# A change to a kernel

A Trainium2 kernel in raw Bass. Each change is traced through the code before it is run; then its result is given, and at the end why.

## The inputs

From the reference program:

~~~python
D_MODEL = 1024
BATCH = 1
SEQ = 512
DEPTH = 2
HEAD_DIM = 64
SCALE = HEAD_DIM ** -0.5
ROPE_THETA = 10000.0
NORM_EPS = 1e-5
BAND = 128
A_HEADS = 8
A_KV_HEADS = 2
A_GROUP = A_HEADS // A_KV_HEADS
CMP_BLOCK = 32
CMP_STRIDE = 16
CMP_HIDDEN = 256
SEL_BLOCK = 64
SEL_TOPK = 16
NSA_WINDOW = 512
NSA_QBLOCK = 64
N_BRANCH = 3
B_HEADS = 8
B_KV_HEADS = 2
B_GROUP = B_HEADS // B_KV_HEADS
B_WINDOW = 128
C_HEADS = 16
C_PATTERNS = ((128, 1), (512, 4), (2048, 16))
A_Q = A_HEADS * HEAD_DIM
A_KV = A_KV_HEADS * HEAD_DIM
A_GATES = A_HEADS * N_BRANCH
B_Q = B_HEADS * HEAD_DIM
B_KV = B_KV_HEADS * HEAD_DIM
EVEN_IN = A_Q + 6 * A_KV + A_GATES + B_Q + 2 * B_KV
EVEN_MIX = A_Q + B_Q
ODD_IN = 3 * C_HEADS * HEAD_DIM
ODD_MIX = C_HEADS * HEAD_DIM
FFN_HIDDEN = -(-8 * D_MODEL // (3 * 256)) * 256
N_EVEN = (DEPTH + 1) // 2
N_ODD = DEPTH // 2
N_EVEN_2 = (DEPTH + 1) // 2
N_ODD_2 = DEPTH // 2
EPS = 1e-6
NEG_INF = -1e30
Q_BLOCK = 128
FOX_WIDTH = D_MODEL // 2
FOX_HEAD_DIM = 64
def setup_inputs(seed=0):
    out = dict(first_inputs(seed))
    for name, value in second_inputs(seed + 1).items():
        if name != "x":
            out[name + "_2"] = value
    return out
def setup_inputs(seed=0):
    import zlib
    import numpy as np
    out = dict(_drawn_inputs(seed))
    spreads = {}
    factors = {'attn_norm': 3.366,
     'cmp_pe_k': 8.0,
     'cmp_pe_v': 5.282,
     'sinks': 5.37,
     'g_mix_post_2': 2.758,
     'g_cross_pre_2': 3.58,
     'g_cross_post_2': 3.038,
     'g_ffn_pre_2': 2.822,
     'g_ffn_post_2': 4.235,
     'c_conv_b_2': 4.156,
     'c_b_a_2': 54.064,
     'c_b_i_2': 23.384}
    for name, (base, spread) in spreads.items():
        noise = np.random.default_rng([zlib.crc32(name.encode()), seed]).standard_normal(out[name].shape)
        drawn = base * np.exp(spread * noise) if base else spread * noise
        out[name] = __import__('jax').numpy.asarray(drawn.astype(out[name].dtype))
    for name, factor in factors.items():
        out[name] = (out[name] * factor).astype(out[name].dtype)
    return out
~~~

## The kernel

This version passes the check below. Parts that the changes do not touch are left out, as marked.

~~~python
from contextlib import ExitStack
import numpy as np
import concourse.bass as bass
from concourse import mybir
P = 128
D = 1024
KT = D // P
T = 512
TB = T // P
MEM = 256
MB = MEM // P
FF = 2816
# ... lines 13 to 17 left out
CT = 8
CW = CT * P
RING = 4
# ... lines 21 to 32 left out
    ("qkv", 24, 1), ("out_o", 8, 1), ("gu1", 2 * FJ, 1), ("dn1", KT, DN_CHUNKS),
    ("ab_in", 25, 1), ("ab_out", 8, 1), ("xkv0", 16, 1), ("xq0", 8, 1), ("xo0", 8, 1),
    ("gu2", 2 * FJ, 1), ("dn2", KT, DN_CHUNKS),
    ("c_u", 4, 1), ("rec", 16, 1), ("c_out", 8, 1), ("xkv1", 16, 1), ("xq1", 8, 1), ("xo1", 8, 1),
    ("gu3", 2 * FJ, 1), ("dn3", KT, DN_CHUNKS),
]
CHUNK0, BANK0 = {}, {}
_c = _g = 0
for _name, _m, _q in LINEARS:
    CHUNK0[_name], BANK0[_name] = _c, _g
    _c += _m * _q
    _g += {"rec": 28, "cmp": 0}.get(_name, _m)
N_CHUNKS = _c
TILES = {name: m for name, m, _ in LINEARS}
CMP_CHUNKS = 8
CMP_AFTER = 5
def in_e_chunk(m):
    return m + min(max(m - CMP_AFTER, 0), CMP_CHUNKS)
def cmp_chunk(q):
    return CMP_AFTER + 1 + 2 * q
REC = [("u", 4), ("u", 5), ("u", 6), ("l", 0), ("u", 7), ("l", 1), ("g", 0), ("g", 1), ("l", 2), ("l", 3),
       ("g", 2), ("g", 3), ("g", 4), ("g", 5), ("g", 6), ("g", 7)]
REC_CHUNK = {what: CHUNK0["rec"] + p for p, what in enumerate(REC)}
REC_CHUNK.update({("u", m): CHUNK0["c_u"] + m for m in range(4)})
REC_BANK = {what: BANK0["rec"] + sum(4 if kind == "l" else 1 for kind, _ in REC[:p]) for p, what in enumerate(REC)}
REC_BANK.update({("u", m): BANK0["c_u"] + m for m in range(4)})
def rec_evac(what):
    kinds = [kind for kind, _ in REC[:REC.index(what)]]
    return REC_BANK[what] + 1 - (4 * kinds.count("l") if kinds.count("l") < 4 else 0)
GAINS = ["attn0", "ffn0", "attn1", "ffn1", "final"] + [
    f"{n}{i}" for i in range(2)
    for n in ("mix_pre", "mix_post", "cross_pre", "mem", "cross_post", "ffn_pre", "ffn_post")]
SMALL, _at = {}, 0
for _name, _n in [(f"g_{n}", KT) for n in GAINS] + [
        ("sink", 8), ("pe", 32), ("w2v", 128), ("w2k", 256), ("abconv", 12), ("cconv", 32),
        ("cbias", 8), ("ba", 8), ("bi", 8), ("lam", 8), ("bf", 1)]:
    SMALL[_name] = slice(_at, _at + _n)
    _at += _n
N_SMALL = _at
SUMS = ["in_e", "gu0", "qkv", "gu1", "final", "ab_in", "mem0", "ab_out", "xq0", "xo0", "gu2", "dn2",
        "c_u", "mem1", "c_out", "xq1", "xo1", "gu3", "dn3"]
TOGETHER = {"ab_in": 3, "gu2": 3, "c_u": 3, "gu3": 3, "c_out": 3}
ROWS = ["final", "ab_in", "xo0", "gu2", "dn2", "c_u", "xo1", "gu3", "dn3"]
ADDS = {name: KT - 2 if name in ROWS else KT - 1 for name in SUMS}
class Seq:
    def __init__(self):
        self.n, self.i, self.per, self.base = 0, None, 0, 0
    def at(self, n):
        return n if self.i is None else self.i * self.per + (n - self.base)
    def next(self):
        self.n += 1
        return self.at(self.n)
    def enter(self, i, first, per):
        self.i, self.per, self.base, self.before = i, per, first * per, self.n
    def leave(self, times):
        assert self.n - self.before == self.per, (self.n - self.before, self.per)
        self.n = self.before + times * self.per
        self.i = None
def chunk_at(c, i, per):
    return c if i is None else i * per + c
def two_stacks(nc, x_in, mem_in, weights, small_in, tables_in, rope_in, cmpmask_in, sel_dram, out):
    f32, f32r = mybir.dt.float32, mybir.dt.float32r
    ALU, ACT, AX = mybir.AluOpType, mybir.ActivationFunctionType, mybir.AxisListType
    ctx = ExitStack()
    with ctx:
        def sb(name, shape, dt=f32):
            return ctx.enter_context(nc.sbuf_tensor(name, shape, dt))
        def sem(name):
            return ctx.enter_context(nc.semaphore(name))
        x = sb("x", [P, KT, T])
        w_raw = sb("w_raw", [P, RING, CW])
        w_hi = sb("w_hi", [P, RING, CW], f32r)
        w_lo = sb("w_lo", [P, RING, CW], f32r)
        xl = sb("xl", [P, KT, T], f32r)
        rope = sb("rope", [P, 2, T])
        rstd = sb("rstd", [P, T])
        with ExitStack() as over_acc:
            hid, kc_t, cmask = (over_acc.enter_context(nc.sbuf_tensor(name, shape, f32)) for name, shape in
                                (("hid", [P, 2, 2, BLK]), ("kc_t", [P, 2, 32]), ("cmask", [P, TB, 32])))
        with nc.sbuf_tensor("gate_t", [P, TB, 24], f32) as gate_t:
            pass
        acc = sb("acc", [P, T])
        tab = sb("tab", [P, T + 2 * P])
        ident = sb("ident", [P, P])
        ones = sb("ones", [P, P])
        tmpa = sb("tmpa", [P, 2, T])
        tmpb = sb("tmpb", [P, 2, T])
        small = sb("small", [P, N_SMALL])
        den = sb("den", [P, 4, 2])
        negm = sb("negm", [P, 4, 2])
        wgt = sb("wgt", [P, 4, 2])
        c4 = sb("c4", [P, 8])
        c8 = sb("c8", [P, 8])
        lp = sb("lp", [P, 4, 8])
        negsink = sb("negsink", [P, 8])
        cst = sb("cst", [P, 2, 8])
        stat = sb("stat", [P, 3, TB])
        with nc.sbuf_tensor("xh", [P, KT, T], f32r) as xh:
            pass
        y_dn = sb("y_dn", [P, KT, T])
        def place(name, shape, kib, dt=f32):
            if kib == 0:
                with nc.sbuf_tensor(name, shape, dt) as here:
                    return here
            with nc.sbuf_tensor(name + "_below", [P, int(kib * 256)], f32):
                with nc.sbuf_tensor(name, shape, dt) as here:
                    return here
        hh = place("hh", [P, FJ, T], 0, f32r)
        hl = place("hl", [P, FJ, T], 44, f32r)
        z_c = place("z_c", [P, 2, T], 0)
        v_diag = place("v_diag", [P, 2, 4, HD], 0)
        pc_t = place("pc_t", [P, 2, 2, P], 2)
        s_c = place("s_c", [P, 2, 8, 32], 4)
        z_v0 = place("z_v0", [P, 3, T], 4)
        k_r0 = place("k_r0", [P, 3, T], 10)
        q_r0 = place("q_r0", [P, 8, T], 16)
        q_p0 = place("q_p0", [P, 4, T], 32)
        v_t0 = place("v_t0", [P, 3, TB, P], 40)
        gate_f = place("gate_f", [P, T], 46)
        blk = place("blk", [P, 16, 62], 59)
        hid_t = place("hid_t", [P, 2, 256], 63)
        blk_h = place("blk_h", [P, 2, 16, BLK], 67, f32r)
        blk_l = place("blk_l", [P, 2, 16, BLK], 76, f32r)
        rot0 = place("rot0", [P, 2, 2, T], 51)
        mix_h0 = place("mix_h0", [P, 8, T], 16, f32r)
        mix_l0 = place("mix_l0", [P, TB, 8, P], 48, f32r)
        pr = place("pr", [P, 8, T], 64)
        pt = place("pt", [P, 4, T], 80)
        q_r1 = place("q_r1", [P, 8, T], 0)
        k_r1 = place("k_r1", [P, 8, T], 16)
        v_t1 = place("v_t1", [P, 8, TB, P], 32)
        mix_h1 = place("mix_h1", [P, 8, T], 0, f32r)
        mix_l1 = place("mix_l1", [P, TB, 8, P], 48, f32r)
        z_v1 = place("z_v1", [P, 8, T], 48)
        rot1 = place("rot1", [P, 2, 2, T], 69)
        q_f = place("q_f", [P, 4, T], 0)
        k_f = place("k_f", [P, 4, T], 8)
        z_vf = place("z_vf", [P, 4, T], 16)
        v_tf = place("v_tf", [P, 4, TB, P], 24)
        gated = place("gated", [P, 4, 2 + T], 32)
        conv_f = place("conv_f", [P, 4, T], 41)
        cum = place("cum", [8, T], 57)
        cum_r = place("cum_r", [P, T], 49, f32r)
        sel_r = place("sel_r", [P, 4, P], 53, f32r)
        fw = place("fw", [8, 4, T], 59)
        sel = place("sel", [P, 4, P], 59)
        q_x = place("q_x", [P, 8, T], 0)
        k_x = place("k_x", [P, 8, MEM], 16)
        v_x = place("v_x", [P, MB, D], 24)
        mem_h = place("mem_h", [P, KT, MEM], 32, f32r)
        mem_l = place("mem_l", [P, KT, MEM], 40, f32r)
        y_mid = place("y_mid", [P, KT, T], 48)
        mem = place("mem", [P, KT, MEM], 64)
        z_vx = place("z_vx", [P, 8, MEM], 72)
        rstd_m = place("rstd_m", [P, MEM], 87)
        i_l = place("i_l", [P, 8, T], 0)
        gate_r = place("gate_r", [P, 8, T], 0)
        y_l = place("y_l", [P, 8, T], 0, f32r)
        u_r = place("u_r", [P, 8, T], 16)
        y_h = place("y_h", [P, 8, T], 16, f32r)
        r_l = place("r_l", [P, 8, T], 32)
        u_h = place("u_h", [P, 8, T], 48, f32r)
        decay = place("decay", [P, 8, T], 48)
        u_l = place("u_l", [P, 8, T], 64, f32r)
        z_u = place("z_u", [P, 4, 3 + T], 80)
        ps = ctx.enter_context(nc.psum_tensor("ps", [P, 8, T], f32))
        S_BANKS, PT_BANKS, MISC = (0, 1, 2), (3, 6), 7
        NORMED_BANKS, RSTD_BANK = (4, 5), 6
        IDLE_BANK = 6
        w_in = [sem(f"w_in{s}") for s in range(RING)]
        hi_ready = sem("hi_ready")
        lo_ready = sem("lo_ready")
        chunk_done = sem("chunk_done")
        evac_done = sem("evac_done")
        const_in, small_in_sem = sem("const_in"), sem("small_in_sem")
        x_in_sem = [sem(f"x_in{j}") for j in range(KT // 2)]
        tab_in = sem("tab_in")
        mem_in_sem = sem("mem_in_sem")
        out_done = sem("out_done")
        pool_set = sem("pool_set")
        dve_self = sem("dve_self")
        act_self = sem("act_self")
        x_ready = sem("x_ready")
        xh_ready, sq_ready = sem("xh_ready"), sem("sq_ready")
        xl_ready = sem("xl_ready")
        acc_ready = sem("acc_ready")
        ss_done = sem("ss_done")
        last_sq, rows_set = sem("last_sq"), sem("rows_set")
        rows_ready, rstd_ready = sem("rows_ready"), sem("rstd_ready")
        var_done = sem("var_done")
        sd_done = sem("sd_done")
        silu_ready, prod_ready = sem("silu_ready"), sem("prod_ready")
        hh_ready, hl_ready = sem("hh_ready"), sem("hl_ready")
        swap_ready = sem("swap_ready")
        proj_ready = sem("proj_ready")
        s_ready, sm_done, p_ready = sem("s_ready"), sem("sm_done"), sem("p_ready")
        pt_ready = sem("pt_ready")
        pt_copied = [sem("pt_copied_dve"), sem("pt_copied_act")]
        o_done = sem("o_done")
        wgt_ready, pn_ready = sem("wgt_ready"), sem("pn_ready")
        vt_ready, vt_copied = sem("vt_ready"), sem("vt_copied")
        mixh_ready, mixl_ready = sem("mixh_ready"), sem("mixl_ready")
        act_in, act_out = sem("act_in"), sem("act_out")
        cmp_ps = sem("cmp_ps")
        cmp_act, cmp_turned = sem("cmp_act"), sem("cmp_turned")
        cmp_vk = sem("cmp_vk")
        blk_copied, blk_added = sem("blk_copied"), sem("blk_added")
        blk_hi, cmp_blk = sem("blk_hi"), sem("cmp_blk")
        cmp_hid = sem("cmp_hid")
        cmp_scored, cmp_masked, cmp_exped = sem("cmp_scored"), sem("cmp_masked"), sem("cmp_exped")
# ... lines 243 to 266 left out
        def tokens(t):
            return slice(t * P, (t + 1) * P)
# ... lines 269 to 288 left out
        def new_group(t, half, *more):
            return dict(name=(t, half, *more), t=t, half=half)
        def steps_layer0():
            def pair(branch, t, j):
# ... lines 293 to 297 left out
                for b, h in enumerate((j, j + 4)):
                    rows = slice(b * HD, (b + 1) * HD)
                    q = q_r0[rows, j + (4 if branch == "B" else 0), tokens(t)]
                    k = k_r0[rows, which, first * P:(t + 1) * P]
                    vals = [v_t0[:, which, kb, rows] for kb in range(first, t + 1)]
# ... lines 303 to 305 left out
                                    gate=None if branch == "B" else gate_t[:, t, at:at + 1]))
                return two
            def main(t):
                g = new_group(t, 0)
                return [step(g, pair(branch, t, j), branch == "sel", False)
                        for j in range(4) for branch in ("sel", "win")]
            def other(t):
                g = new_group(t, 1)
                return [step(g, pair("B", t, j)) for j in range(4)]
            return in_turns([(main(3), main(0)), (main(2), other(0) + other(1)),
                             (main(1), other(2) + other(3))], (4, 5))
        def steps_causal(q, k, v, halves, scale, banks, forget=False):
            def group(t, half):
                g = new_group(t, half)
                steps = []
                for i in range(4):
                    two, j = [], 4 * half + i
                    for b in range(2):
                        rows = slice(b * HD, (b + 1) * HD)
                        qk = [(q[rows, j, tokens(t)], k[rows, j, 0:(t + 1) * P])]
                        if forget:
                            qk.append((sel_r[rows, j, :], cum_r[rows, 0:(t + 1) * P]))
                        vals = [v[:, j, kb, rows] for kb in range(t + 1)]
                        two.append(unit(qk, (t + 1) * P, tab[:, T - (t + 1) * P:T], scale, [(rows, i, vals)]))
                    steps.append(step(g, two))
                return steps
            return in_turns([(group(a, half), group(b, half))
                             for a, b in ((3, 0), (2, 1)) for half in range(halves)], banks)
        def steps_memory(banks):
            def group(t, half):
                two = []
                for a in range(2):
                    h = 2 * half + a
                    qk = [(q_x[:, 2 * h + c, tokens(t)], k_x[:, 2 * h + c, :]) for c in range(2)]
                    places = [(slice(0, P), 2 * a + c,
                               [v_x[:, kb, h * 256 + c * P:h * 256 + (c + 1) * P] for kb in range(MB)])
                              for c in range(2)]
                    two.append(unit(qk, MEM, tab[:, 0:MEM], 1 / 16, places))
                return [step(new_group(t, half), two)]
            return in_turns([(group(t, 0), group(t, 1)) for t in range(TB)], banks)
        U0 = steps_layer0()
        U1 = steps_causal(q_r1, k_r1, v_t1, 2, SCALE, (4, 5, MISC))
        UF = steps_causal(q_f, k_f, v_tf, 1, SCALE, (4, 5, MISC), forget=True)
        UX = steps_memory((4, 5, MISC))
        TURN, LAG = 3, 4
        CMP_STEPS = [(3, 0), (0, 2), (2, 14), (1, 26)]
        CMP_ORDER = [t for t, _ in CMP_STEPS]
        def ended(steps, t, half):
            return [s + 1 for s, st in enumerate(steps) if st["ends"] and st["group"]["name"] == (t, half)][0]
        block = ctx.enter_context(nc.Block())
        @block.sync
        def _(sp):
            def load(c, slot, i=None):
                sp.dma_start(w_raw[:, slot, :],
                             weights[c] if i is None else
                             weights[bass.ds(c, 1)].rearrange("a p n -> p (a n)")).then_inc(w_in[slot], 16)
            def load_x(m):
                sp.dma_start(x[:, m:m + 2], x_in[:, m:m + 2]).then_inc(x_in_sem[m // 2], 16)
            load_x(0)
            load(0, 0)
            load(1, 1)
            for m in range(2, KT, 2):
                load_x(m)
            load(2, 2)
            sp.dma_start(ident[:], tables_in[:, 0:P]).then_inc(const_in, 16)
            load(3, 3)
            sp.dma_start(rope[:], rope_in).then_inc(const_in, 16)
            sp.dma_start(tab[:], tables_in[:, P:P + T + 2 * P]).then_inc(const_in, 16)
            with sp.Fori(1, N_CHUNKS // RING) as i:
                for u in range(RING):
                    sp.wait_ge(lo_ready, i * RING + (u + 1 - RING))
                    load(i * RING + u, u, i)
            for c in range(N_CHUNKS // RING * RING, N_CHUNKS):
                sp.wait_ge(lo_ready, c + 1 - RING)
                load(c, c % RING)
            for m in range(0, KT, 2):
                sp.wait_ge(x_ready, X_TOTAL - KT + m + 2)
                sp.dma_start(out[:, m:m + 2], x[:, m:m + 2]).then_inc(out_done, 16)
            sp.wait_ge(out_done, KT // 2 * 16)
        @block.gpsimd
        def _(pool):
            nc.gpsimd.memset(ones[:], 1.0).then_inc(pool_set, 1)
            def low(slot):
                nc.gpsimd.tensor_tensor(w_lo[:, slot], w_raw[:, slot], w_hi.bitcast(f32)[:, slot],
                                        ALU.subtract).then_inc(lo_ready, 1)
            def lows(a, b):
                def one(c):
                    pool.wait_ge(hi_ready, c + 1)
                    if c >= RING:
                        pool.wait_ge(chunk_done, c + 1 - RING)
                    low(c % RING)
                head = min(b, max(RING, -(-a // RING) * RING))
                whole = max(0, (b - head) // RING)
                for c in range(a, head):
                    one(c)
                if whole:
                    before = head // RING - 1
                    with pool.Fori(before, before + whole) as i:
                        for u in range(RING):
                            pool.wait_ge(hi_ready, i * RING + (u + 1 + RING))
                            pool.wait_ge(chunk_done, i * RING + (u + 1))
                            low(u)
                for c in range(head + whole * RING, b):
                    one(c)
            def sum_up(name):
                first = list(TOGETHER).index(name) * (KT - 1)
                before = sum(ADDS[n] for n in SUMS[:SUMS.index(name)])
                for m in range(1, KT - 1):
                    pool.wait_ge(sq_ready, first + m + 1)
                    if m > 1:
                        pool.wait_ge(acc_ready, before + m - 1)
                    nc.gpsimd.tensor_tensor(acc[:], acc[:], tmpa[:, m % 2], ALU.add).then_inc(acc_ready, 1)
            pairs_seen = Seq()
            def attention(steps):
                for st in steps:
                    n = pairs_seen.next() - 1
                    pool.wait_ge(wgt_ready, n + 1)
                    for a, u in enumerate(st["two"]):
                        p = pr[:, (2 * n + a) % 8, 0:u["nk"]]
                        w = wgt[:, n % 4, a:a + 1]
                        gate = ones[:, 0:1] if u["gate"] is None else u["gate"]
                        nc.gpsimd.tensor_scalar(p, p, w, gate, ALU.mult, ALU.mult).then_inc(pn_ready, 1)
            pool.wait_ge(lo_ready, FIRST_TILES)
            lows(FIRST_TILES, CHUNK0["out_e"] + LEAD)
            attention(U0)
            lows(CHUNK0["out_e"] + LEAD, CHUNK0["out_o"] + LEAD)
            attention(U1)
            lows(CHUNK0["out_o"] + LEAD, CHUNK0["ab_in"] + LEAD + 1)
            sum_up("ab_in")
            lows(CHUNK0["ab_in"] + LEAD + 1, CHUNK0["ab_out"] + LEAD)
            attention(UF)
            lows(CHUNK0["ab_out"] + LEAD, CHUNK0["xo0"] + LEAD)
            attention(UX)
            lows(CHUNK0["xo0"] + LEAD, CHUNK0["gu2"] + LEAD + 1)
            sum_up("gu2")
            lows(CHUNK0["gu2"] + LEAD + 1, CHUNK0["c_u"] + LEAD + 1)
            sum_up("c_u")
            lows(CHUNK0["c_u"] + LEAD + 1, CHUNK0["xo1"] + LEAD)
            attention(UX)
            lows(CHUNK0["xo1"] + LEAD, CHUNK0["gu3"] + LEAD + 1)
            sum_up("gu3")
            lows(CHUNK0["gu3"] + LEAD + 1, N_CHUNKS)
        @block.tensor
        def _(pe):
            xl_s, mixl, hl_s = Seq(), Seq(), Seq()
            accs, vts, pairs_seen = Seq(), Seq(), Seq()
            mts, projs, rows_s = Seq(), Seq(), Seq()
            def keep_busy(n, bank):
                for _ in range(n):
                    nc.tensor.matmul(ps[:, bank, 0:2 * P], ones[:], rope[:, 0, 0:2 * P], start=True, stop=True)
            def product(dst, slot, tile, hi, lo, first, last):
                w = slice(tile * P, (tile + 1) * P)
                nc.tensor.matmul(dst, w_hi[:, slot, w], hi, start=first, stop=False)
                nc.tensor.matmul(dst, w_hi[:, slot, w], lo, start=False, stop=False)
                return nc.tensor.matmul(dst, w_lo[:, slot, w], hi, start=False, stop=last)
            def linear(name, n_k, rhs, n=T, ready=None, after_first=None, looped=True, in_fourth=None):
                c0, g0, tiles = CHUNK0[name], BANK0[name], TILES[name]
                per_tile = -(-n_k // CT)
                def out_tile(m, i, hooks={}):
                    g = g0 + m
                    if i is not None:
                        pe.wait_ge(evac_done, i * RING + (g - 3))
                    elif g >= 4:
                        pe.wait_ge(evac_done, g - 3)
                    for k in range(n_k):
                        c = c0 + m * per_tile + k // CT
                        if k % CT == 0:
# ... lines 473 to 478 left out
                        last = product(ps[:, g % 4, 0:n], c % RING, k % CT, hi, lo, k == 0, k == n_k - 1)
                        if k % CT == CT - 1 or k == n_k - 1:
# ... lines 481 to 515 left out
                for m in range(whole * RING, tiles):
                    out_tile(m, None)
            def x_tiles(m, k):
                return xh[:, k, :], xl[:, k, :]
            def mix_tiles(hi, lo):
                return lambda m, k: (hi[:, k, :], lo[:, :, k, :])
            def x_tile_ready(k):
                pe.wait_ge(xl_ready, xl_s.next())
            def mix_tile_ready(n):
                def ready(k):
                    if k == 0:
                        keep_busy(2, IDLE_BANK)
                        pe.wait_ge(mixl_ready, n)
                return ready
            def sum_squares(n=T):
                accs.n += KT - 1
                pe.wait_ge(vt_copied, vts.n)
                pe.wait_ge(acc_ready, accs.n)
                nc.tensor.matmul(ps[:, MISC, 0:n], ones[:], acc[:, 0:n], start=True,
                                 stop=True).then_inc(ss_done, 1)
            def row_sums(between=None):
                accs.n += KT - 2
                rows_s.next()
                pe.wait_ge(vt_copied, vts.n)
                pe.wait_ge(acc_ready, accs.n)
                for t in range(TB):
                    nc.tensor.matmul(ps[:, MISC, t:t + 1], acc[:, tokens(t)], ones[:, 0:1], start=t == 0,
                                     stop=False)
                if between is not None:
                    keep_busy(2, between)
                pe.wait_ge(last_sq, rows_s.n)
                for t in range(TB):
                    last = nc.tensor.matmul(ps[:, MISC, t:t + 1], tmpa[:, 1, tokens(t)], ones[:, 0:1],
                                            start=False, stop=t == TB - 1)
                last.then_inc(ss_done, 1)
            def norm_rows(behind, wait=8):
                bank = BANK0[behind] % 4
                pe.wait_ge(evac_done, BANK0[behind] - 3)
                row_sums(bank if wait < 8 else None)
                keep_busy(2, bank)
                broadcast_rows()
                keep_busy(wait, bank)
            def broadcast_rows():
                pe.wait_ge(rows_ready, rows_s.n)
                for t in range(TB):
                    last = nc.tensor.matmul(ps[:, MISC, tokens(t)], stat[:, 2, t:t + 1].broadcast_to([P, P]),
                                            ident[:], start=True, stop=True)
                last.then_inc(rstd_ready, 1)
            def transpose_values(z, tiles, free_bank=None):
                for j in range(tiles):
                    n = vts.next()
                    if j == 4:
                        keep_busy(4, free_bank)
                    if n > 4:
                        pe.wait_ge(vt_copied, n - 4)
                    bank = 4 + (n - 1) % 4
                    for kb in range(TB):
                        last = nc.tensor.transpose(ps[:, bank, tokens(kb)], z[:, j, tokens(kb)], ident[:])
                    last.then_inc(vt_ready, 1)
            def attention(steps, hooks, last_of=None):
                s0 = pairs_seen.n
                pairs_seen.n += len(steps)
                for s in range(len(steps) + LAG):
                    if s < len(steps):
                        two = [(u, 2 * (s0 + s) + a) for a, u in enumerate(steps[s]["two"])]
                        for u, n in two:
                            if n >= 3:
                                pe.wait_ge(sm_done, n - 2)
                        parts = len(two[0][0]["qk"])
                        for c in range(parts):
                            for u, n in two:
                                q, k = u["qk"][c]
                                last = nc.tensor.matmul(ps[:, S_BANKS[n % 3], 0:u["nk"]], q, k,
                                                        start=c == 0, stop=c == parts - 1)
                                if c == parts - 1:
                                    last.then_inc(s_ready, 1)
                    if TURN <= s < len(steps) + TURN:
                        for a, u in enumerate(steps[s - TURN]["two"]):
                            n = 2 * (s0 + s - TURN) + a
                            pe.wait_ge(pn_ready, n + 1)
                            if n >= 2:
                                pe.wait_ge(pt_copied[a], n // 2)
                            for kb in range(u["nk"] // P):
                                last = nc.tensor.transpose(ps[:, PT_BANKS[a], tokens(kb)],
                                                           pr[:, n % 8, tokens(kb)], ident[:])
                            last.then_inc(pt_ready, 1)
                    if s >= LAG:
                        st, n = steps[s - LAG], 2 * (s0 + s - LAG)
                        g = st["group"]
                        if st["begins"] and mts.n + g["after"]:
                            pe.wait_ge(mixl_ready, mts.n + g["after"])
                        for a in range(2):
                            pe.wait_ge(pt_copied[a], (n + a) // 2 + 1)
                        for places in side_by_side(st["two"]):
                            blocks = len(places[0][3])
                            for kb in range(blocks):
                                for a, rows, column, values in places:
                                    last = nc.tensor.matmul(
                                        ps[rows, g["bank"], tokens(column)], values[kb],
                                        pt[:, (n + a) % 4, tokens(kb)],
                                        start=st["opens"] and kb == 0,
                                        stop=st["closes"] and kb == blocks - 1)
                        if not st["closes"] and not st["opens"]:
                            last = last_of(st)
                        last.then_inc(o_done, 1)
                    for hook in hooks.get(s, []):
                        hook()
                mts.n += 1 + max(st["group"]["number"] for st in steps)
            pe.wait_ge(pool_set, 1)
            def compress(q):
                c = cmp_chunk(q)
                kv = q // 4
                pe.wait_ge(lo_ready, c + 1)
                if q % 4 == 0:
                    pe.wait_ge(cmp_blk, kv + 1)
                dst = ps[0:BLK, 4 + kv, 0:256]
                for a in range(4):
                    k = 4 * (q % 4) + a
                    w = slice(a * 256, (a + 1) * 256)
                    nc.tensor.matmul(dst, blk_h[:, kv, k, :], w_hi[:, c % RING, w], start=k == 0, stop=False)
                    nc.tensor.matmul(dst, blk_l[:, kv, k, :], w_hi[:, c % RING, w], start=False, stop=False)
                    last = nc.tensor.matmul(dst, blk_h[:, kv, k, :], w_lo[:, c % RING, w],
                                            start=False, stop=k == 15)
                last.then_inc(chunk_done, 1)
            def turn_hidden():
                pe.wait_ge(cmp_act, 2)
                for kv in range(2):
                    for j in range(2):
                        last = nc.tensor.transpose(ps[:, 6, (2 * kv + j) * BLK:(2 * kv + j + 1) * BLK],
                                                   hid_t[0:BLK, kv, j * P:(j + 1) * P], ident[0:BLK, 0:BLK])
                last.then_inc(cmp_turned, 1)
            def second_layer():
                pe.wait_ge(cmp_hid, 1)
                for j in range(2):
                    nc.tensor.matmul(ps[:, MISC, 0:62], col("w2k", j * P, (j + 1) * P), hid[:, 0, j, 0:62],
                                     start=j == 0, stop=j == 1)
                for g in range(2):
                    for j in range(2):
                        last = nc.tensor.matmul(ps[0:31, MISC, 128 + g * HD:128 + (g + 1) * HD],
                                                hid[:, 1, j, g * 31:(g + 1) * 31],
                                                col("w2v", j * HD, (j + 1) * HD), start=j == 0, stop=j == 1)
                last.then_inc(cmp_ps, 1)
            for _ in range(14):
                nc.tensor.matmul(ps[:, IDLE_BANK, 0:P], ones[:], ones[:], start=True, stop=True)
            for m in range(FIRST_TILES):
                pe.wait_ge(hi_ready, m + 1)
                for k in range(2):
                    if m == 0:
                        x_tile_ready(k)
                    hi, lo = x_tiles(m, k)
                    w = slice(k * P, (k + 1) * P)
                    nc.tensor.matmul(ps[:, BANK0["in_e"] + m, :], w_hi[:, m, w], hi, start=k == 0, stop=False)
                    nc.tensor.matmul(ps[:, BANK0["in_e"] + m, :], w_hi[:, m, w], lo, start=False, stop=False)
            for m in range(FIRST_TILES):
                pe.wait_ge(lo_ready, m + 1)
                for k in range(2):
                    w = slice(k * P, (k + 1) * P)
                    nc.tensor.matmul(ps[:, BANK0["in_e"] + m, :], w_lo[:, m, w], xh[:, k, :], start=False,
                                     stop=False)
            for k in range(2, KT):
                x_tile_ready(k)
                for m in range(FIRST_TILES):
                    last = product(ps[:, BANK0["in_e"] + m, :], m, k, *x_tiles(m, k), False, k == KT - 1)
                    if k == KT - 1:
                        last.then_inc(chunk_done, 1)
            sum_squares()
            pe.wait_ge(const_in, CONST_DMAS * 16)
            for m in range(FIRST_TILES, 17):
# ... lines 684 to 701 left out
            for t in range(TB):
                last = nc.tensor.transpose(ps[:, 3, t * 32:t * 32 + 24], gate_f[0:24, tokens(t)],
                                           ident[0:24, 0:24])
            last.then_inc(cmp_ps, 1)
            def cmp_scores(i, t):
                def run():
# ... lines 708 to 711 left out
                    for j in range(4):
                        last = nc.tensor.matmul(ps[:, MISC, j * 64:(j + 1) * 64], q_p0[:, j, tokens(t)],
# ... lines 714 to 716 left out
            def cmp_transposes(i):
                def run():
# ... lines 719 to 723 left out
                    for g in range(2):
                        last = nc.tensor.transpose(
                            ps[:, MISC, 256 + g * P:256 + (g + 1) * P],
                            s_c[:, i % 2, 4 * g:4 * g + 4, :].rearrange("p h c -> p (h c)"), ident[:])
                    last.then_inc(cmp_flipped, 1)
                return run
            def cmp_values(st):
# ... lines 731 to 733 left out
                for a, u in enumerate(st["two"]):
                    rows, j, _ = u["places"][0]
                    last = nc.tensor.matmul(ps[rows, g["bank"], tokens(j)], v_diag[:, a, j, :],
# ... lines 737 to 768 left out
            def memory_attention(e):
# ... lines 770 to 776 left out
                for j in range(4):
# ... lines 778 to 780 left out
                    for a in range(2):
                        for kb in range(MB):
                            last = nc.tensor.transpose(
                                ps[:, bank, kb * 256 + a * P:kb * 256 + (a + 1) * P],
                                z_vx[:, 2 * j + a, tokens(kb)], ident[:])
# ... lines 786 to 880 left out
        def _(act):
# ... lines 882 to 884 left out
            def high(c, i=None, per=0):
# ... lines 886 to 891 left out
                A(w_hi[:, s], w_raw[:, s], ACT.Copy).then_inc(hi_ready, 1)
# ... lines 893 to 941 left out
            def split_mix(g, hi, pairs):
                act.wait_ge(o_done, pairs)
                A(hi[:, 4 * g["half"]:4 * g["half"] + 4, tokens(g["t"])],
                  ps[:, g["bank"], :].rearrange("p (f q) -> p f q", f=4), ACT.Copy).then_inc(mixh_ready, 1)
            def attention(steps, hooks, hi=xh):
                s0 = n_.pairs.n
                n_.pairs.n += len(steps)
                for s in range(len(steps) + LAG):
                    slot = (s0 + s) % 4
                    def exponential(a):
                        u, n = steps[s]["two"][a], 2 * (s0 + s) + a
                        p = pr[:, n % 8, 0:u["nk"] + (u["sink"] is not None)]
                        act.wait_ge(sm_done, n + 1)
                        A(p, p, ACT.Exp, scale=-1.0, bias=negm[:, slot, a:a + 1],
                          accum_out=den[:, slot, a:a + 1]).then_inc(p_ready, 1)
                    def copy_turned():
# ... lines 958 to 962 left out
                        A(pt[:, n % 4, 0:nk], ps[:, PT_BANKS[1], 0:nk], ACT.Copy).then_inc(pt_copied[1], 1)
# ... lines 964 to 1253 left out
        def _(dve):
# ... lines 1255 to 1269 left out
            def publish(m, name):
                dve.wait_ge(xh_ready, n_.xh.next())
                accumulate(m)
                V.scalar_tensor_tensor(out=xl[:, m], in0=x[:, m], scalar=gain(name, m),
                                       in1=fp(xh)[:, m], op0=ALU.mult,
                                       op1=ALU.subtract).then_inc(xl_ready, 1)
                n_.xl.next()
            def publish_from_bank(m, name):
# ... lines 1278 to 1284 left out
                V.scalar_tensor_tensor(out=xl[:, m], in0=ps[:, NORMED_BANKS[m % 2], :], scalar=gain(name, m),
                                       in1=fp(xh)[:, m], op0=ALU.mult,
                                       op1=ALU.subtract).then_inc(xl_ready, 1)
# ... lines 1288 to 1291 left out
            def publish_first(m, gname):
                dve.wait_ge(xh_ready, n_.xh.next())
                V.scalar_tensor_tensor(out=xl[:, m], in0=x[:, m], scalar=gain(gname, m),
                                       in1=fp(xh)[:, m], op0=ALU.mult,
                                       op1=ALU.subtract).then_inc(xl_ready, 1)
# ... lines 1297 to 1339 left out
            def split_mix(g, hi, lo):
                dve.wait_ge(mixh_ready, n_.mixh.next())
                rows, t = slice(4 * g["half"], 4 * g["half"] + 4), g["t"]
                dst = xl[:, rows, tokens(t)] if lo is None else lo[:, t, rows, :]
                V.tensor_tensor(dst, ps[:, g["bank"], :].rearrange("p (f q) -> p f q", f=4),
                                fp(hi)[:, rows, tokens(t)], ALU.subtract).then_inc(mixl_ready, 1)
            def attention(steps, hooks, hi=xh, lo=None):
                s0 = n_.pairs.n
                n_.pairs.n += len(steps)
                for s in range(len(steps) + LAG):
                    slot = (s0 + s) % 4
                    for a, u in enumerate(steps[s]["two"] if s < len(steps) else []):
# ... lines 1352 to 1355 left out
                        if u["sink"] is not None:
                            start = negsink[:, u["sink"]:u["sink"] + 1]
                            V.tensor_copy(pr[:, n % 8, nk:nk + 1], start)
                        dve.wait_ge(s_ready, n + 1)
                        V.tensor_tensor_reduce(out=pr[:, n % 8, 0:nk], in0=ps[:, S_BANKS[n % 3], 0:nk],
                                               in1=u["mask"], scale=-u["scale"], scalar=start, op0=ALU.add,
                                               op1=ALU.min,
                                               accum_out=negm[:, slot, a:a + 1]).then_inc(sm_done, 1)
                    if TURN <= s < len(steps) + TURN:
# ... lines 1365 to 1369 left out
                        V.tensor_copy(pt[:, n % 4, 0:nk], ps[:, PT_BANKS[0], 0:nk]).then_inc(pt_copied[0], 1)
                    if 1 <= s <= len(steps):
                        dve.wait_ge(p_ready, 2 * (s0 + s))
                        before = (slot - 1) % 4
# ... lines 1374 to 1378 left out
            def gate_up(f):
                name = f"gu{f}"
                c0, g0 = CHUNK0[name], BANK0[name]
                def pair(j, i):
# ... lines 1383 to 1396 left out
                    V.tensor_tensor(at(hl), tmpb[:, j % 2], at(fp(hh)), ALU.subtract).then_inc(hl_ready, 1)
# ... lines 1398 to 1432 left out
            def first_low(m):
                dve.wait_ge(xh_ready, n_.xh.next())
                V.scalar_tensor_tensor(out=xl[:, m], in0=x[:, m], scalar=gain("attn0", m), in1=fp(xh)[:, m],
                                       op0=ALU.mult, op1=ALU.subtract).then_inc(xl_ready, 1)
# ... lines 1437 to 1439 left out
            for c in range(FIRST_TILES):
                dve.wait_ge(hi_ready, c + 1)
                V.tensor_tensor(w_lo[:, c], w_raw[:, c], fp(w_hi)[:, c], ALU.subtract).then_inc(lo_ready, 1)
# ... lines 1443 to 1453 left out
            for m in range(17):
# ... lines 1455 to 1476 left out
                if m in (2, 4):
                    kv = m // 2 - 1
                    dve.wait_ge(blk_hi, kv + 1)
                    V.tensor_tensor(blk_l[:, kv, :, 0:62], blk[:], fp(blk_h)[:, kv, :, 0:62], ALU.subtract).then_inc(cmp_blk, 1)
# ... lines 1481 to 1497 left out
            def cmp_scores(i, t):
# ... lines 1499 to 1508 left out
                V.tensor_tensor(s_c[:, i % 2], s_c[:, i % 2], cst[:, 0].rearrange("p (h o) -> p h o", o=1)
                                .broadcast_to([P, 8, 32]), ALU.subtract).then_inc(cmp_masked, 1)
# ... lines 1511 to 1607 left out
            def publish_memory(e):
                for m in range(KT):
                    dve.wait_ge(mem_hi, n_.memh.next())
                    accumulate(m, MEM)
                    V.scalar_tensor_tensor(out=mem_l[:, m], in0=mem[:, m], scalar=gain(f"mem{e}", m),
                                           in1=fp(mem_h)[:, m], op0=ALU.mult,
                                           op1=ALU.subtract).then_inc(mem_ready, 1)
# ... lines 1615 to 1649 left out
            for m, bank in tiles("ab_in"):
# ... lines 1651 to 1661 left out
                if m == 5:
                    dve.wait_ge(act_out, n_.act_out.next())
                    for b in range(2):
                        V.tensor_tensor(cum_r[b * HD + 32:b * HD + 40], cum[:], fp(cum_r)[0:8],
                                        ALU.subtract).then_inc(cum_ready, 1)
# ... lines 1667 to 1691 left out
            def split_conv(j):
                dve.wait_ge(feat_hi, j + 1)
                V.tensor_tensor(xl[:, 4 + j], conv_f[:, j], fp(xh)[:, 4 + j], ALU.subtract).then_inc(feat_ready, 1)
# ... lines 1695 to 1721 left out
            def conv_low(m):
                dve.wait_ge(u_hi, m + 1)
                V.tensor_tensor(u_l[:, m], ps[:, 4 + m % 3, :], fp(u_h)[:, m], ALU.subtract).then_inc(proj_ready, 1)
# ... lines 1725 to 1739 left out
            def state_low(k):
                dve.wait_ge(feat_hi, 4 + k + 1)
                V.tensor_tensor(y_l[:, k], r_l[:, k], fp(y_h)[:, k], ALU.subtract).then_inc(feat_ready, 1)
# ... lines 1743 to 1838 left out
def _chunks(w):
    t = _weight_tiles(w)
    pad = -t.shape[2] % CT
# ... lines 1842 to 1844 left out
    return t.reshape(m, p, k // CT, CT * c).transpose(0, 2, 1, 3).reshape(-1, P, CW)
# ... lines 1846 to 1924 left out
~~~

## The check

Each version is built for the chip and then run in the instruction-level simulator with its race detector on. The run must end, and the outputs must be finite and agree with the reference within bounds. A version can fail by a data race, a semaphore race, a deadlock, NaN or inf, wrong values, a read of memory that it has not written, or a refusal by the build. The simulator fills memory that was never written with NaN and refuses most reads of bytes that still belong to an earlier tile.

## Change 1, to the kernel above

~~~diff
--- before.py
+++ after.py
@@ -113,6 +113,8 @@
             pass
         acc = sb("acc", [P, T])
         tab = sb("tab", [P, T + 2 * P])
+        with nc.sbuf_tensor("ident_words", [P, P], f32r) as ident_words:
+            pass
         ident = sb("ident", [P, P])
         ones = sb("ones", [P, P])
         tmpa = sb("tmpa", [P, 2, T])
@@ -157,6 +159,7 @@
         mix_h0 = place("mix_h0", [P, 8, T], 16, f32r)
         mix_l0 = place("mix_l0", [P, TB, 8, P], 48, f32r)
         pr = place("pr", [P, 8, T], 64)
+        pr_words = place("pr_words", [P, 8, T], 64, f32r)
         pt = place("pt", [P, 4, T], 80)
         q_r1 = place("q_r1", [P, 8, T], 0)
         k_r1 = place("k_r1", [P, 8, T], 16)
@@ -596,8 +599,8 @@
                             if n >= 2:
                                 pe.wait_ge(pt_copied[a], n // 2)
                             for kb in range(u["nk"] // P):
-                                last = nc.tensor.transpose(ps[:, PT_BANKS[a], tokens(kb)],
-                                                           pr[:, n % 8, tokens(kb)], ident[:])
+                                last = nc.tensor.transpose(ps[:, PT_BANKS[a], tokens(kb)].bitcast(f32r),
+                                                           pr_words[:, n % 8, tokens(kb)], ident_words[:])
                             last.then_inc(pt_ready, 1)
                     if s >= LAG:
                         st, n = steps[s - LAG], 2 * (s0 + s - LAG)
~~~

### Trace

1. The diff, hunk by hunk.
- Hunk 1: opens and at once frees an SBUF tensor `ident_words`, [128, 128] f32r, just before `ident = sb("ident", [P, P])`.
- Hunk 2: adds `pr_words`, [128, 8, 512] f32r, placed at 64 KiB, the offset of `pr`.
- Hunk 3: in the TensorE `attention`, the transposes of the probabilities read `pr_words` and `ident_words` instead of `pr` and `ident`, and write PSUM banks 3 and 6 through `.bitcast(f32r)`. No wait or increment changes.

2. Space and addresses. `ident_words` is freed by `pass`, so `ident`, of the same 512 bytes per partition, takes its bytes, as `acc` does over `hid`, `kc_t` and `cmask`. `place` frees its tensor on return, so `pr_words` covers 64 to 80 KiB above the base of `place`, byte for byte with `pr`, ending where `pt` begins. Nothing grows and no other tensor moves.

3. Ordering of the changed transposes. In U0, `s0 = 0` and `TURN = 3`. At s = 3, a = 0: n = 0, `pe.wait_ge(pn_ready, 1)`, slot 0, bank 3. At a = 1: n = 1, `pn_ready >= 2`, slot 1, bank 6. At s = 4: n = 2 and 3 also wait `pt_copied[a] >= 1`, so each bank has been copied out once. In a middle trip, s = 7: n = 8, slot 0 again, `pn_ready >= 9`, `pt_copied[0] >= 4`. The last trip, s = len(steps) + 2, has n = 2·len(steps) − 2 and −1, and needs `pn_ready` at 2·len(steps), which GpSimd reaches with two increments per step. Could the transpose read slot n % 8 early? The increment sits on the last writer, `nc.gpsimd.tensor_scalar(p, p, w, gate, ...).then_inc(pn_ready, 1)`, so the physical bytes are complete. Semaphore counts and bank turns are those of before.

4. Who writes `ident_words` under that name? The only writer of those bytes is `sp.dma_start(ident[:], tables_in[:, 0:P]).then_inc(const_in, 16)`, and TensorE waits `const_in >= CONST_DMAS * 16` before attention. The destination is `ident`, typed f32. The diff adds no instruction, so `ident_words` is never written. It is the earlier of the two tensors, and its bytes belong to `ident` from that DMA onward.

5. Who writes `pr_words` under that name? The writers of slot n are `V.tensor_tensor_reduce(out=pr[:, n % 8, 0:nk], ...)`, `A(p, p, ACT.Exp, ...)` and the GpSimd `tensor_scalar`, all on `pr`, all with f32 outputs. None names `pr_words`. Compare the other overlays: `mix_h0` is written as `A(hi[...], ...)`, and `w_hi` as `A(w_hi[:, s], w_raw[:, s], ACT.Copy)`. In every printed case an f32r tensor is written under its own name by a compute engine, then viewed the other way with `bitcast(f32)` or `fp(...)`. `pr_words` and `ident_words` break that pattern. At s = 3, n = 0, kb = 0 the transpose reads `pr_words[:, 0, 0:128]` and `ident_words[:]`, bytes owned by `pr` and `ident`. The simulator refuses most reads of bytes that still belong to another tile, so this read is likely to be stopped, and then on every schedule.

6. Are the operands legal? Both SBUF inputs are f32r and the output is viewed as f32r, so the dtypes agree. The Trainium skill, "PSUM — Partial Sum Buffer", states that a transpose writes its input dtype uncast and that PSUM writes take 4-byte dtypes; f32r is 4 bytes. Each output is 128 columns at offsets 0, 128, 256, 384 of one bank, aligned. A second question is whether the build demands that f32r operands be produced by a write of that dtype. The Trainium skill, "DMA: Bandwidth & Descriptors", treats an f32r destination as a cast, which shows the type is not a plain relabelling. Whether the build refuses an f32r operand with no f32r writer, the Trainium skill does not say. The use of separate names rather than `pr.bitcast(f32r)` leaves the build no producer under those names to inspect, so a refusal is possible but not established.

7. Readers of the banks. `V.tensor_copy(pt[:, n % 4, 0:nk], ps[:, PT_BANKS[0], 0:nk])` and the ScalarE copy of bank 6 read the same tensor `ps` as f32; their waits are in lines left out and the diff does not touch them. Any rounding by the f32r path would appear only in the final values, after step 5 is met.

8. Weighing. Ordering and space close on steps 2 and 3. A refusal by the build would come first in time but rests on unknown builder behaviour. The read of `pr_words` and `ident_words`, never written under those names, follows from printed lines and occurs on every schedule. The forecast is a refused read at the first changed transpose of U0.

Verdict before the run: it reads memory that it has not written, or goes out of bounds (chance of passing: 17 in 100).

### Result

The version read memory that it had not written, or went out of bounds.

~~~text
RuntimeError: Attempt to read data for sbuf tensor ident_words (id: 19) accessed memory that's potentially conflicting with
  - ident (line 99, 
~~~

## Trying a fix

Steps 4 and 5 found this fault. The message names `ident_words` as the tensor read and `ident` as the owner of its bytes; id 19 belongs to `ident_words`, line 99 to `ident`, where the message is cut. `pr_words` over `pr` has no writer under its name either, and gets a view of the written tensor too.

~~~diff
--- before.py
+++ after.py
@@ -114,7 +114,6 @@
         acc = sb("acc", [P, T])
         tab = sb("tab", [P, T + 2 * P])
-        with nc.sbuf_tensor("ident_words", [P, P], f32r) as ident_words:
-            pass
         ident = sb("ident", [P, P])
+        ident_words = ident.bitcast(f32r)
         ones = sb("ones", [P, P])
         tmpa = sb("tmpa", [P, 2, T])
@@ -160,5 +159,5 @@
         mix_l0 = place("mix_l0", [P, TB, 8, P], 48, f32r)
         pr = place("pr", [P, 8, T], 64)
-        pr_words = place("pr_words", [P, 8, T], 64, f32r)
+        pr_words = pr.bitcast(f32r)
         pt = place("pt", [P, 4, T], 80)
         q_r1 = place("q_r1", [P, 8, T], 0)
~~~

Both names become views of the tensors that the DMA and the softmax write, so every read finds written bytes under their owner, and waits and addresses stay as they were. The view is taken as in `w_hi.bitcast(f32)`. The risk is that the build now sees f32 writers behind f32r operands and refuses them, which the separate tensors hid. A smaller risk is a rounding of the probabilities in the transpose. Chance of passing: 60 in 100.

The patched version was refused by the build.

~~~text
DOES NOT COMPILE: [INTERNAL_ERROR] [NCC_INLA001] Unhandled exception with message: === BIR verification failed ===
Reason: Instruction output is consumed by FP32r matmult I-1597 but is not rounded to FP32r
Instruction: I-59
Opcode: DMACopy
Instruction Source: (DMACopy: I-59)Source Kernel "kernel:"File "kernel.py",line 372
Output index: 0
Argument AP:
Access Pattern: [[128,128],[1,128]]
Offset: 0
Memory Location: {ident}@SB<0,109696>(128x512)#Internal DebugInfo: <ident||[128, 128]>
[cut]
~~~

### A second try, on top of the first

The first fault is gone, but the patch fell short: the build now finds a producer that does not round. I-59 is the load at line 372, `sp.dma_start(ident[:], tables_in[:, 0:P])`; it writes `ident`, placed at 109696, as f32, and the FP32r matmult I-1597 consumes it, one of the changed transposes. The separate, unwritten tensors had hidden this. `pr_words` is likely next: the reduction, the exponential and the GpSimd product all write `pr` as f32. A repair has to supply compute writes typed f32r, under the names that the transposes read. `ident` must stay f32 for the unchanged transposes, so `ident_words` gets its own 512 bytes and a GpSimd copy, counted by `pool_set`. The last writer of each probability slot, `tensor_scalar`, writes `pr_words` over `pr`, as only that product feeds the transpose.

~~~diff
--- before.py
+++ after.py
@@ -115,5 +115,5 @@
         tab = sb("tab", [P, T + 2 * P])
         ident = sb("ident", [P, P])
-        ident_words = ident.bitcast(f32r)
+        ident_words = sb("ident_words", [P, P], f32r)
         ones = sb("ones", [P, P])
         tmpa = sb("tmpa", [P, 2, T])
@@ -159,5 +159,5 @@
         mix_l0 = place("mix_l0", [P, TB, 8, P], 48, f32r)
         pr = place("pr", [P, 8, T], 64)
-        pr_words = pr.bitcast(f32r)
+        pr_words = place("pr_words", [P, 8, T], 64, f32r)
         pt = place("pt", [P, 4, T], 80)
         q_r1 = place("q_r1", [P, 8, T], 0)
@@ -427,5 +427,8 @@
                         w = wgt[:, n % 4, a:a + 1]
                         gate = ones[:, 0:1] if u["gate"] is None else u["gate"]
-                        nc.gpsimd.tensor_scalar(p, p, w, gate, ALU.mult, ALU.mult).then_inc(pn_ready, 1)
+                        nc.gpsimd.tensor_scalar(pr_words[:, (2 * n + a) % 8, 0:u["nk"]], p, w, gate,
+                                                ALU.mult, ALU.mult).then_inc(pn_ready, 1)
+            pool.wait_ge(const_in, CONST_DMAS * 16)
+            nc.gpsimd.tensor_copy(ident_words[:], ident[:]).then_inc(pool_set, 1)
             pool.wait_ge(lo_ready, FIRST_TILES)
             lows(FIRST_TILES, CHUNK0["out_e"] + LEAD)
@@ -683,4 +686,5 @@
             sum_squares()
             pe.wait_ge(const_in, CONST_DMAS * 16)
+            pe.wait_ge(pool_set, 2)
             for m in range(FIRST_TILES, 17):
                 g, c = BANK0["in_e"] + m, in_e_chunk(m)
~~~

Each f32r operand now has an f32r compute writer under its own name, and `pool_set` at 2 orders the copy before the transposes. The copy waits only for the constant loads, which wait for nothing. Risks: 512 more bytes per partition, which the printed tensors leave room for by a narrow margin; one instruction that reads `pr` and writes `pr_words` over the same bytes; and probabilities now rounded to f32r, which may exceed the bounds. The rounding weighs most. Chance of passing: 60 in 100.

The patched version passed the check.

The pass confirms that the build accepts f32r transposes once GpSimd writes both operands as f32r, and that the 512 added bytes fit; the patched version was not run on a chip. The patch cures the fault and keeps the change. It gives up full f32 probabilities; the outputs stay within this check's bounds on its inputs. The added `pool_set` wait and the `pr_words` write were not tested apart. The second try says that the f32r writes have to come from compute instructions under the names that the transposes read; the runs do not show that much, since an f32r write through a view of `pr`, or by a DMA that casts, was not tried.

## Why change 1 failed

Two rules decide the case. The first comes from the check: most reads of a tensor are refused while its bytes belong to another tensor. An overlay such as `mix_h0` over `q_r0` escapes it when it is written under its own name before the read, as `split_mix` writes its `hi`; the call that passes `mix_h0` is in lines left out.

The second comes from the build's refusal of the first try: what an FP32r matmult consumes must be rounded to FP32r by the instruction that writes it, if that is a load from a kernel input or computes the values (a `memset` is not held to it). A view with `bitcast(f32r)` renames the dtype and rounds nothing. Before the change both rules held, because the transposes read `pr` and `ident` as f32, under the names and the dtype in which they are written.

On a chip the bytes are complete and ordered by `const_in` and `pn_ready`, so to the name under which they are read only the checker objects. The lack of rounding is a separate matter, which the build refused before any run in the first try; the separate, unwritten names of change 1 had hidden it.

The trace in hindsight. Steps 4 and 5 decided it: `ident_words` has no writer under its name, and the first read is at s = 3, n = 0, kb = 0. Step 5's list of writers omits `V.tensor_copy(pr[:, n % 8, nk:nk + 1], start)`, which also writes under the name `pr` and changes nothing in the conclusion. Step 5 is also wrong to count `w_hi` among the overlays, as it has bytes of its own, and to say that every printed f32r tensor is then viewed the other way: no f32 view of `w_lo` or `xl` is printed. The run of change 1 does not show whether `pr_words` alone would be refused. Step 6's doubt was sound: the build did demand a rounding writer once the first try made the DMA's f32 output the operand. Its remark that `pr.bitcast(f32r)` would give the build a producer to inspect pointed to that refusal, which the separate, unwritten names kept out of sight. Step 7's rounding question is answered only as far as the check goes: the patched version, whose probabilities are written as f32r, stays within the bounds.

To carry over. When a change adds a second SBUF tensor over existing bytes, for another dtype or for any other reason, find the line that writes those bytes under the new name before its first read; with none, the simulator refuses most such reads even when the semaphores order them. For an f32r operand of TensorE that line must also write f32r, if it is a load from a kernel input or computes the values (a `memset` is not held to it), since the build refuses a `bitcast` of bytes that such a line wrote as f32.
